# A change to a kernel

A Trainium2 kernel in raw Bass. Each change is traced through the code before it is run; then its result is given, and at the end why.

## The inputs

From the reference program:

~~~python
D_MODEL = 4096
BATCH = 1
SEQ = 256
DEPTH = 1
MLA_HEADS = 16
Q_LORA_RANK = 1024
KV_LORA_RANK = 512
QK_NOPE_DIM = 128
QK_ROPE_DIM = 64
QK_HEAD_DIM = QK_NOPE_DIM + QK_ROPE_DIM
V_HEAD_DIM = 128
MLA_WIDTH = MLA_HEADS * V_HEAD_DIM
ROPE_THETA = 10000.0
Q_BLOCK = 128
DIL_GROUPS = ((128, 1), (512, 4), (2048, 16))
N_DIL_GROUPS = 3
DSWA_HEADS_PER_GROUP = 8
DSWA_HEADS = N_DIL_GROUPS * DSWA_HEADS_PER_GROUP
DSWA_HEAD_DIM = 128
DSWA_QKV_WIDTH = DSWA_HEADS * DSWA_HEAD_DIM
DSWA_WIDTH = DSWA_HEADS_PER_GROUP * DSWA_HEAD_DIM
REL_BUCKETS = 32
REL_MAX_DISTANCE = 1024
DEEPNORM_ALPHA = (2.0 * DEPTH) ** 0.25
DEEPNORM_BETA = (8.0 * DEPTH) ** -0.25
LN_EPS = 1e-5
RMS_EPS = 1e-6
NEG_INF = -1e30
IN_SPLITS = (
    Q_LORA_RANK,
    KV_LORA_RANK + QK_ROPE_DIM,
    DSWA_QKV_WIDTH,
    DSWA_QKV_WIDTH,
    DSWA_QKV_WIDTH,
    MLA_WIDTH,
    DSWA_WIDTH,
    D_MODEL,
    D_MODEL,
)
IN_WIDTH = sum(IN_SPLITS)
DSWA_V_START = IN_OFFSETS[3]
~~~

The reference program's inputs, by name, type and shape:

~~~text
x: float32 [1, 256, 4096]
emb_ln_g: float32 [4096]
emb_ln_b: float32 [4096]
rel_bias: float32 [32, 24]
w_in: float32 [1, 4096, 22080]
q_a_norm_g: float32 [1, 1024]
w_q_b: float32 [1, 1024, 3072]
kv_a_norm_g: float32 [1, 512]
w_kv_b: float32 [1, 512, 4096]
w_o_mla: float32 [1, 2048, 4096]
w_o_dswa: float32 [1, 1024, 4096]
w_out: float32 [1, 4096, 4096]
ln_g: float32 [1, 4096]
ln_b: float32 [1, 4096]
~~~

## The kernel

This version passes the check below. Parts that the changes do not touch are left out, as marked.

~~~python
import numpy as np
from contextlib import ExitStack, contextmanager
import concourse.bass as bass
from concourse import mybir
F32 = mybir.dt.float32
F32R = mybir.dt.float32r
ALU = mybir.AluOpType
ACT = mybir.ActivationFunctionType
AX = mybir.AxisListType
P = 128
D = 4096
SEQ = 256
TT = SEQ // P
# ... lines 14 to 17 left out
GROUPS = ((128, 1), (512, 4), (2048, 16))
NG, GH = len(GROUPS), 8
DS_W = GH * HD
QKV_W = NG * DS_W
# ... lines 22 to 27 left out
COL_DQ = COL_KVA + KV_RANK + ROPE
COL_DK = COL_DQ + QKV_W
COL_DV = COL_DK + QKV_W
COL_GM = COL_DV + QKV_W
COL_GD = COL_GM + MLA_W
COL_RM = COL_GD + DS_W
COL_RD = COL_RM + D
RES, LEN = TT, P
NDR, NDL = 2 * RES - 1, 2 * LEN - 1
ROWLEN = NDR * NDL
PITCH = 768
CW = 512
RING = 4
XPARTS = D // CW
AHEAD = 3
Z_CUTS = (0, 2, 4, 8, 16, 24, 32)
WARM = 3
# ... lines 45 to 53 stand in the diff
def is_seven(g):
    return g % QUADS in SEVEN
def sevens_before(g):
# ... lines 57 to 85 left out
        self.slots, self.kt, self.width, self.side = slots, kt, width, side
# ... lines 87 to 90 left out
def sections():
    def full(col, per, side, w="in"):
        return Chunk(w, col, per, "h", KT // 2, 2, CW, side)
# ... lines 94 to 96 left out
    half = (KV_RANK + ROPE) // 2
    body = []
    for g in range(NG):
# ... lines 100 to 107 stand in the diff
        Section("start", None,
                [full(COL_QA, 0, "hT")]
                + [Chunk("in", COL_KVA + half * n, 0, "h", KT // 2, 2, half, s) for n, s in ((0, "qa0"), (1, "kva0"))]
                + [full(COL_QA + CW, 0, "kva1")]),
        Section("gates", None,
                [full(COL_GM, 0, "qa1")] + [full(COL_GM + CW * n, 0, f"gm{n - 1}") for n in (1, 2, 3)]),
# ... lines 114 to 116 left out
        Section("dq0", None, [full(COL_DQ, 0, "mla_last")]),
# ... lines 118 to 142 left out
def at(i, per, base):
    return base if i is None else i * per + base
# ... lines 145 to 153 left out
    for ci, c in enumerate(section.chunks):
# ... lines 155 to 157 left out
class Steps:
    def __init__(self, engine, sem):
        self.engine, self.sem, self.n, self.i, self.per = engine, sem, 0, None, 0
    def enter(self, i, per):
        self.i, self.per, self.base = i, per, self.n
    def leave(self, turns_):
        if self.i is not None:
            assert self.n - self.base == self.per, (self.sem, self.n - self.base)
            self.n = self.base + self.per * turns_
            self.i = None
    def done(self, ins):
        ins.then_inc(self.sem, 1)
        self.n += 1
    def wait(self):
        self.engine.wait_ge(self.sem, at(self.i, self.per, self.n))
# ... lines 173 to 179 left out
def z_piece_of(k):
    return [n for n, end in enumerate(Z_CUTS[1:]) if k < end][0]
def bias_dmas(head):
    return TT if head < QUAD else 1
def bias_arrivals(head):
    return 16 * sum(bias_dmas(n) for n in range(head + 1) if n % 2 == head % 2)
def program(nc, x, emb_g, emb_b, rel_bias, w_in, qa_g, w_qb, kva_g, w_kvb, w_om, w_od, w_out, ln_g, ln_b, out):
    ident_c = nc.inline_tensor(np.eye(P, dtype=np.float32), name="identity_const").ap()
# ... lines 188 to 194 stand in the diff
        base = (nc.sbuf_base + 31) // 32 * 32
        OPER = base
        RINGS = OPER + 64 * K
        R_A = RINGS + 48 * K
        R_B = R_A + 32 * K
        R_C = R_B + 16 * K
        SMALL = R_C + 32 * K
        def sb(name, at_, shape, dt=F32):
            return nc.alloc_sbuf_tensor_at(name, shape, dt, offset=at_).ap()
# ... lines 204 to 232 left out
        gm_sb = sb("gm_sb", R_C, [P, TT, MLA_W])
        kva_hi = sb("kva_hi", R_C + 16 * K, [P, KV_RANK // P, SEQ], F32R)
        kva_lo = sb("kva_lo", R_C + 20 * K, [P, KV_RANK // P, SEQ], F32R)
        qa_sb = sb("qa_sb", R_C + 24 * K, [P, TT, Q_RANK])
        q_sb = sb("q_sb", R_C + 24 * K, [P, TT, 2, QHD])
        v_sb = sb("v_sb", R_C + 27 * K, [P, TT, 2, HD])
        qn_hi = sb("qn_hi", R_C + 29 * K, [P, 2, SEQ], F32R)
        a_sb = sb("a_sb", R_C, [P, TT, CW])
        dv_sb = sb("dv_sb", R_C + 4 * K, [P, TT, CW])
        dqT = sb("dqT", R_C + 8 * K, [P, QUAD, SEQ])
# ... lines 243 to 248 stand in the diff
        o = SMALL
        ident = sb("ident", o, [P, P])
# ... lines 251 to 256 left out
        m_sb = sb("m_sb", o + 2944, [P, NG, TT * QUAD])
# ... lines 258 to 261 left out
        TAIL = o + 3328
# ... lines 263 to 282 left out
        sig_m = sb("sig_m", TAIL, [P, TT, CW])
        sig_d = sb("sig_d", TAIL + 4 * K, [P, TT, CW])
# ... lines 285 to 290 left out
        acc = [ctx.enter_context(nc.psum_tensor(f"acc{n}", [P, TT, CW], F32)) for n in range(2)]
        BK = [ctx.enter_context(nc.psum_tensor(f"bank{n}", [P, CW], F32)) for n in range(4)]
        bA, bB, bC, bD = BK
        def sem(name):
            return ctx.enter_context(nc.semaphore(name))
        w_loaded = [sem(f"w_loaded{n}") for n in range(RING)]
        w_hi_ready, w_lo_ready, slot_done, acc_free = (sem(n) for n in ("w_hi_ready", "w_lo_ready", "slot_done", "acc_free"))
        x_loaded = [sem(f"x_loaded{n}") for n in range(XPARTS)]
        consts_loaded, bias_in = sem("consts_loaded"), sem("bias_in")
        vector_step, pool_step, sqrt_ready, var_ready = (sem(n) for n in ("vector_step", "pool_step", "sqrt_ready", "var_ready"))
        gains_ps, gains_ready = sem("gains_ps"), sem("gains_ready")
        z_ready, hT_ps, hT_hi, hT_val, hT_lo = (sem(n) for n in ("z_ready", "hT_ps", "hT_hi", "hT_val", "hT_lo"))
        rows_ps, rows_ready, rows_ready2, rows_stored = (sem(n) for n in ("rows_ps", "rows_ready", "rows_ready2", "rows_stored"))
        sumsq_ready, normed, nT_ps, nT_hi, nT_val, nT_lo = (sem(n) for n in ("sumsq_ready", "normed", "nT_ps", "nT_hi", "nT_val", "nT_lo"))
        kpe_roped, kpe_ps, kpe_hi_ready, kpe_lo_ready = (sem(n) for n in ("kpe_roped", "kpe_ps", "kpe_hi_ready", "kpe_lo_ready"))
        gate_sig = sem("gate_sig")
        (q_evac, q_roped, qnT_ps, qpT_ps, knT_ps, qn_hi_ready, qp_hi_ready, kn_hi_ready, qk_lo_ready, scores, negmax, probs_ready,
         probsT_ps, probsT0, probsT1, o_ps, gated_ready, gT_ps, am_hi_ready, am_lo_ready) = (
            sem(n) for n in ("q_evac", "q_roped", "qnT_ps", "qpT_ps", "knT_ps", "qn_hi_ready", "qp_hi_ready", "kn_hi_ready",
                             "qk_lo_ready", "scores", "negmax", "probs_ready", "probsT_ps", "probsT0", "probsT1", "o_ps",
                             "gated_ready", "gT_ps", "am_hi_ready", "am_lo_ready"))
        (dT_ps, dTA_ready, dTB_ready, dscores, dnegmax, dprobs_ready, dprobsT_ps, dprobsT_ready, do_ps, do_ready,
         mdiff_ready, mexp_ready, mix_ready, bT_ps, b_hi_ready, b_lo_ready) = (
# ... lines 314 to 319 stand in the diff
            sem(n) for n in ("r_sig", "merged", "mT_ps", "mTA_ready", "mTB_ready", "m_hi", "m_lo", "h_done",
                             "ln_zeroed", "ln_raw_loaded", "ln_hi", "ln_lo", "last_ps", "last_taken", "shift_ready", "shift_ps",
# ... lines 322 to 330 stand in the diff
        out_rows = out[0].rearrange("(p t) d -> p t d", t=TT)
        weights = {"in": w_in[0], "qb": w_qb[0], "kvb": w_kvb[0], "om": w_om[0], "od": w_od[0], "out": w_out[0]}
# ... lines 333 to 337 left out
        def offsets(t, n):
            return (acc[0][:, 0, :], acc[0][:, 1, :], bA[:, :], bB[:, :], bC[:, :], acc[1][:, 0, :], acc[1][:, 1, :])[(t * LAST_BLOCKS + n) % 7]
# ... lines 340 to 351 left out
        def chunk_index(section, i, ci):
            return at(i, section.per_chunk, section.chunk0 + ci)
        def wait_slot_done(engine, section, i, n):
            engine.wait_ge(slot_done, at(i, section.per_slot, section.slot0 + n + 1))
        def wait_before_rewrite(engine, semaphore, section, i, n):
            if i is not None or section.slot0 + n >= RING:
                engine.wait_ge(semaphore, at(i, section.per_slot, section.slot0 + n - RING + 1))
# ... lines 359 to 368 left out
        def _(sp):
# ... lines 370 to 373 left out
            def quad_loads():
                for g in range(NQ):
# ... lines 376 to 379 left out
                        sp.wait_ge(slot_done, SEC["start"].per_slot - (2 if g == 2 else 0))
                    elif g >= RAWS and is_seven(g - RAWS):
# ... lines 382 to 388 stand in the diff
            for s in SECTIONS:
                if s.name == "gates":
                    quad_loads()
                with turns(nc, sp, s) as i:
                    first = [c.col if i is None else sp.snap(i * c.per + c.col) for c in s.chunks]
                    bare = [m for c, _, j, m in slots_of(s) if i is not None and j == 0 and c.col == 0]
                    for c, ci, j, n in slots_of(s):
                        if n not in bare:
                            wait_before_rewrite(sp, w_lo_ready, s, i, n + 1 if n + 1 in bare else n)
                        if s.name == "gates" and n == 3:
                            sp.wait_ge(quad_done, NQ - 1)
                        rows = weights[c.w][j * c.kt * P:(j + 1) * c.kt * P]
# ... lines 401 to 407 left out
        def _(pe):
            def product(s, i, c, ci, j, n):
                if j == 0 and (i is not None or s.chunk0 + ci >= 2):
                    pe.wait_ge(acc_free, at(i, s.per_chunk, s.chunk0 + ci - 1))
                pe.wait_ge(w_lo_ready, at(i, s.per_slot, s.slot0 + n + 1))
# ... lines 413 to 429 left out
            def direct_quad(p, q):
# ... lines 431 to 434 left out
                for i in range(2):
                    for t in range(TT):
                        if q == 0 and p:
                            if i == 0 and t == 0:
                                pe.wait_ge(p1_out, p)
# ... lines 440 to 530 left out
            def norm_pair(src, b, event):
                bank = BK[event % 2]
# ... lines 533 to 539 left out
            def mla_side(step, unit1, head1, chunks):
                if step == 1:
                    pe.wait_ge(q_roped, unit1)
                    pe.wait_ge(acc_free, chunks)
# ... lines 544 to 574 left out
                elif step == 6:
                    for hh, ready in ((0, probsT0), (1, probsT1)):
                        pe.wait_ge(ready, unit1)
                        for t in range(TT):
                            for kt in range(TT):
                                ins = pe.matmul(bD[:, (2 * hh + t) * HD:(2 * hh + t + 1) * HD], probsT[:, hh, kt, tok(t)],
                                                v_sb[:, kt, hh, :], start=kt == 0, stop=kt == TT - 1)
                    ins.then_inc(o_ps, 1)
                elif step == 7:
                    pe.wait_ge(gated_ready, unit1)
                    for hh in range(2):
# ... lines 586 to 606 stand in the diff
                            pe.wait_ge(dTB_ready, at(i, 2 * NG, 2 * g + 2))
                        for t in range(TT):
# ... lines 609 to 625 stand in the diff
                                ins = pe.matmul(bD[:, (h % 2) * SEQ + t * P:(h % 2) * SEQ + (t + 1) * P],
                                                dprobsT[:, kt * SEQ + t * P:kt * SEQ + (t + 1) * P], v,
                                                start=kt == 0, stop=kt == kw // P - 1)
                        ins.then_inc(do_ps, 1)
            def side(s, i, c, ci, j):
# ... lines 631 to 644 left out
                elif c.side == "qa1":
                    if j == 6:
                        pe.wait_ge(normed, 2)
                        pe.wait_ge(c_done, 4 * PAIRS)
# ... lines 649 to 651 left out
                    pe.wait_ge(kpe_lo_ready, 1)
                elif c.side in ("mla", "mla_kv", "mla_last"):
# ... lines 654 to 663 stand in the diff
                    if j == 8:
                        pe.wait_ge(mix_ready, at(i, 1, 1))
                    for hh in range(2):
                        for t in range(TT):
                            ins = pe.transpose(BK[j - 8][:, hh * SEQ + t * P:hh * SEQ + (t + 1) * P],
                                               o_sb[:, 0, t, 2 * (j - 8) + hh, :], ident)
                    ins.then_inc(bT_ps, 1)
                elif c.side in ("yd", "yd6", "yd_last") and j in (2, 3):
                    if j == 2:
                        pe.wait_ge(merged, at(i, 1, 1 if i is not None else 7 if c.side == "yd6" else 8))
# ... lines 674 to 680 left out
            pe.transpose(bD[:, 0:NV], vecs[:, :], ident[0:NV, 0:NV]).then_inc(gains_ps, 1)
# ... lines 682 to 684 left out
            for s in SECTIONS:
                if s.name == "gates":
                    column_pairs()
                with turns(nc, pe, s) as i:
                    for c, ci, j, n in slots_of(s):
# ... lines 690 to 698 left out
                        if c.left == "b" and j == 0:
                            pe.wait_ge(b_lo_ready, GH // 2)
# ... lines 701 to 708 left out
            def shift_to_rows(t):
                pe.wait_ge(shift_ready, t + 1)
                pe.transpose(bD[0:ROWS, tok(t)], shift_cols[:, t, 0:ROWS], ident).then_inc(shift_ps, 1)
# ... lines 712 to 730 left out
        def _(act):
# ... lines 732 to 736 left out
            def split_hi(s, i, c, n):
                act.wait_ge(w_loaded[n % RING], at(i, s.per_slot // RING * 16, ((s.slot0 + n) // RING + 1) * 16))
                wait_before_rewrite(act, slot_done, s, i, n)
                w = c.kt * c.width
                act.activation(w_hi[:, n % RING, 0:w], w_raw[:, n % RING, 0:w], ACT.Copy).then_inc(w_hi_ready, 1)
# ... lines 742 to 758 left out
            def t_high(n):
                act.wait_ge(t_made, n + 1)
                act.activation(t_hi[:, n, :, :], t_val[:, :, :], ACT.Copy).then_inc(t_hi_ready, 1)
            def quad_high(g):
                r, h = g % RAWS, g % HIS
                if g >= HIS:
                    act.wait_ge(quad_done, g - HIS + 1)
# ... lines 766 to 773 left out
                act.activation(q_hi[h][:, 0:4, :], q_raw[r][:, :, :], ACT.Copy).then_inc(q_hi_ready, 1)
                if is_seven(g):
                    act.activation(q_hi[h][:, 4:7, :], q_sum[sevens_before(g) % 2][:, :, :], ACT.Copy).then_inc(q_hi_ready, 1)
            def first_product_out(p):
# ... lines 778 to 784 stand in the diff
                    act.wait_ge(c_done, 4 * p + n)
                    act.activation(c, c, ACT.Sigmoid).then_inc(c_gated, 1)
            def column_pairs():
                for g in range(NQ):
                    p, q = g // QUADS, g % QUADS
# ... lines 790 to 796 stand in the diff
                for n in range(AHEAD):
                    split_hi(SEC["gates"], None, SEC["gates"].chunks[0], n)
                gate_pair(PAIRS - 1)
# ... lines 800 to 807 left out
            def mla_side(step, u1, h1, amd):
                if step == 1:
                    act.wait_ge(qnT_ps, u1)
                    act.activation(qn_hi[:, :, :].rearrange("p a b -> p (a b)"), bA[:, :], ACT.Copy).then_inc(qn_hi_ready, 1)
# ... lines 812 to 817 left out
                    act.activation(kn_hi[:, :, :].rearrange("p a b -> p (a b)"), bB[:, :], ACT.Copy).then_inc(kn_hi_ready, 1)
                elif step == 3:
                    for hh, bank in ((0, bD), (1, bA)):
                        act.wait_ge(negmax, h1 + hh)
                        for t in range(TT):
                            c = 2 * hh + t
                            ins = act.activation(probs[:, hh, t, :], bank[:, t * SEQ:(t + 1) * SEQ], ACT.Exp,
                                                 bias=stat[:, 8 + c:9 + c], scale=MLA_SCALE, accum_out=stat[:, 12 + c:13 + c])
                        ins.then_inc(probs_ready, 1)
                elif step == 5:
                    act.wait_ge(probsT_ps, h1 + 1)
                    act.activation(probsT[:, 1, :, :].rearrange("p a b -> p (a b)"), bC[:, :], ACT.Copy).then_inc(probsT1, 1)
                elif step == 7:
                    act.wait_ge(gT_ps, u1)
# ... lines 832 to 847 stand in the diff
            def side(s, i, c, ci, j, n):
                if (c.side, j) in T_STEPS:
# ... lines 850 to 853 left out
                elif c.side == "qa0" and j == 2:
                    act.wait_ge(rows_ps, 1)
                    half = (ROWLEN + 1) // 2
                    act.activation(rowsb[:, 0:half], bA[0:NG * GH, 0:half], ACT.Copy).then_inc(rows_ready, 1)
                elif c.side == "kva1":
                    if j == 1:
                        act.wait_ge(acc_free, 3)
# ... lines 861 to 865 left out
                    if j == 8:
                        act.wait_ge(kpe_ps, 1)
                        act.activation(kpeT[0:ROPE, :], bC[0:ROPE, 0:SEQ], ACT.Copy).then_inc(kpe_hi_ready, 1)
                elif c.side == "qa1":
                    if j == 1:
                        act.wait_ge(acc_free, 4)
# ... lines 872 to 875 left out
                        norm_val(2 * KT, j - 6, j - 4)
                elif c.side[:2] == "gm" and j == 0 and c.side != "gm3_kv":
# ... lines 878 to 884 stand in the diff
                    step = j + 4 if c.side == "mla_kv" else j
# ... lines 886 to 897 stand in the diff
                    if j == 0:
                        wait_slot_done(act, s, i, n - 1)
                        act.activation(gate_sb[:, :, :], acc[(s.chunk0 + ci - 1) % 2][:, :, :], ACT.Sigmoid).then_inc(gate_sig, 1)
                    if j == 1:
                        act.wait_ge(mdiff_ready, at(i, 1, 1))
                        act.activation(wgt[:, :, :], wgt[:, :, :], ACT.Exp).then_inc(mexp_ready, 1)
                    if j in (8, 9):
                        act.wait_ge(bT_ps, at(i, 2, j - 7))
                        act.activation(b_hi[:, bass.ds(i * QUAD + 2 * (j - 8), 2), :], BK[j - 8][:, :].rearrange("p (a b) -> p a b", a=2),
                                       ACT.Copy).then_inc(b_hi_ready, 1)
# ... lines 908 to 911 left out
                elif c.side == "rd_split" and 1 <= j:
# ... lines 913 to 915 left out
                    for b in (2 * (j - 1), 2 * (j - 1) + 1):
                        act.activation(oper_hi[:, 2 * b:2 * b + 2, :], mT[:, 2 * b:2 * b + 2, :], ACT.Copy).then_inc(m_hi, 1)
                elif c.side in ("yd", "yd6") and j == 2:
                    act.wait_ge(mT_ps, at(i, 2, 1 if i is not None else 13))
                    act.activation(mT[:, bass.ds(i * 4, 2) if i is not None else slice(24, 26), :], bA[:, :].rearrange("p (a b) -> p a b", a=2), ACT.Copy).then_inc(mTA_ready, 1)
                elif c.side == "yd_last":
                    if j in (2, 3):
                        act.wait_ge(mT_ps, 14 + j - 1)
                        k = 28 + 2 * (j - 2)
                        act.activation(oper_hi[:, k:k + 2, :], BK[j - 2][:, :].rearrange("p (a b) -> p a b", a=2), ACT.Copy).then_inc(m_hi, 1)
                elif c.side == "fin6" and j in (6, 8, 10, 12):
                    cols = slice((j - 6) // 2 * D // 4, ((j - 6) // 2 + 1) * D // 4)
                    act.wait_ge(ln_raw_loaded, 64)
                    act.activation(ln_rows_sb[:, cols], ln_raw[:, cols], ACT.Copy).then_inc(ln_hi, 1)
            act.wait_ge(gains_ps, 1)
            act.activation(gains[:, :], bD[:, 0:NV], ACT.Copy).then_inc(gains_ready, 1)
# ... lines 932 to 942 left out
            act.dma_start(relb[BUCKETS:BUCKETS + NG, :], group_c).then_inc(bias_in, 16)
# ... lines 944 to 962 left out
        def _(dve):
# ... lines 964 to 995 left out
            def evacuate(s, i, n, pieces):
                wait_slot_done(dve, s, i, n - 1)
                for dst, src in pieces:
                    ins = dve.tensor_copy(dst, src)
                ins.then_inc(acc_free, 1)
# ... lines 1001 to 1098 left out
            def silu(dst, src, sigmoids):
                dve.wait_ge(gate_sig, sigmoids)
                dve.tensor_tensor(dst, dst, src, ALU.mult).then_inc(acc_free, 1)
            def mla_side(step, unit1, head1, gate, am_h, am_l):
# ... lines 1103 to 1118 left out
                elif step == 5:
                    dve.wait_ge(probsT_ps, head1)
                    dve.tensor_copy(probsT[:, 0, :, :].rearrange("p a b -> p (a b)"), bB[:, :]).then_inc(probsT0, 1)
# ... lines 1122 to 1136 left out
            def evacuate_q(s, i, n):
# ... lines 1138 to 1142 left out
                ins.then_inc(acc_free, 1)
            def evacuate_kv(s, i, n):
# ... lines 1145 to 1147 left out
                    dve.tensor_copy(k_sb[:, t], a[:, t, :, 0])
                    ins = dve.tensor_copy(v_sb[:, t], a[:, t, :, 1])
# ... lines 1150 to 1166 stand in the diff
                        if g == 0:
                            b = bias_sb[:, h % 2, :].rearrange("p (t k) -> p t k", t=TT)[:, :, ::-1]
                        else:
                            b = bias_sb[:, h % 2, P - 1::-1].rearrange("p (a k) -> p a k", a=1).broadcast_to([P, TT, P])
                        steps.done(dve.scalar_tensor_tensor(
                            out=y, in0=BK[h % 2][:, 0:TT * kw].rearrange("p (t k) -> p t k", t=TT),
# ... lines 1173 to 1178 left out
            def side(s, i, c, ci, j, n):
                prev = acc[(s.chunk0 + ci - 1) % 2]
# ... lines 1181 to 1206 left out
                elif c.side == "qa0":
                    if j == 0:
                        evacuate(s, i, n, [(qa_sb[:, :, 0:CW], prev[:, :, :])])
                    if j == 2:
                        half = (ROWLEN + 1) // 2
                        dve.wait_ge(rows_ps, 1)
                        dve.tensor_copy(rowsb[:, half:ROWLEN], bB[0:NG * GH, 0:ROWLEN - half]).then_inc(rows_ready2, 1)
# ... lines 1214 to 1225 left out
                elif c.side in ("mla", "mla_kv", "mla_last"):
# ... lines 1227 to 1229 left out
                    unit = i if i is not None else MLA_HEADS // 2 - (1 if c.side == "mla_last" else 2)
                    cols = lambda first, w: bass.ds(i * 2 * w + first, w) if i is not None \
                        else slice(unit * 2 * w + first, unit * 2 * w + first + w)
                    heads = bass.ds(i * 2, 2) if i is not None else slice(2 * unit, 2 * unit + 2)
                    mla_side(step, unit + 1, unit * 2 + 1, lambda t, hh: gm_sb[:, t, cols(hh * HD, HD)],
# ... lines 1235 to 1252 stand in the diff
                elif c.side in ("rm", "rd_split"):
                    if j == 0:
                        dve.wait_ge(r_sig, 1 if c.side == "rm" else 2)
                        dve.sem_inc(acc_free, 1)
# ... lines 1257 to 1261 left out
                            dve.tensor_tensor(oper_lo[:, 2 * b:2 * b + 2, :], mT[:, 2 * b:2 * b + 2, :],
                                              oper_hi[:, 2 * b:2 * b + 2, :].bitcast(F32), ALU.subtract).then_inc(m_lo, 1)
# ... lines 1264 to 1276 stand in the diff
                    if c.side in ("yd", "yd6") and j == 3:
                        dve.wait_ge(mT_ps, at(i, 2, 2 if i is not None else 14))
                        dve.tensor_copy(mT[:, bass.ds(i * 4 + 2, 2) if i is not None else slice(26, 28), :], bB[:, :].rearrange("p (a b) -> p a b", a=2)).then_inc(mTB_ready, 1)
                    if c.side == "yd_last" and j in (2, 3):
                        k = 28 + 2 * (j - 2)
                        dve.wait_ge(m_hi, 13 + j)
                        dve.tensor_tensor(oper_lo[:, k:k + 2, :], BK[j - 2][:, :].rearrange("p (a b) -> p a b", a=2),
# ... lines 1284 to 1303 left out
            def rows_again(i, block0, t):
                cols = bass.ds(i * (2 * CW) + block0 * CW, CW) if i is not None else slice(block0 * CW, (block0 + 1) * CW)
                g, b = emb_rows[block0 % 2][:, 0, :], emb_rows[block0 % 2][:, 1, :]
                if t == 0:
                    dve.wait_ge(x_again[block0 % 2], at(i, 16, 16 * (block0 // 2 + 1)))
                    dve.wait_ge(emb_loaded[block0 % 2], at(i, 32, 32 * (block0 // 2 + 1)))
# ... lines 1310 to 1317 left out
            def residual(s, i, n, block0, prev):
                dve.wait_ge(slot_done, at(i, s.per_slot, s.slot0 + n))
                blocks = SEC["out"].per_chunk
                dve.wait_ge(h_done, at(i, blocks, block0 + 1))
                cols = bass.ds(i * (blocks * CW) + block0 * CW, CW) if i is not None else slice(block0 * CW, (block0 + 1) * CW)
                y = resid[:, :, cols]
                dve.scalar_tensor_tensor(out=y, in0=y, scalar=ALPHA, in1=prev[:, :, :], op0=ALU.mult,
                                         op1=ALU.add).then_inc(acc_free, 1)
                dve.wait_ge(acc_free, at(i, blocks, SEC["out0"].chunk0 + block0 + 1))
# ... lines 1327 to 1468 left out
        def _(pool):
# ... lines 1470 to 1484 left out
            def load_bias(quad, head):
                g, h = head // QUAD, head % QUAD
                b = head % 2
                first = (g * GH + quad * QUAD + h) * PITCH
                n_before = quad * NG * QUAD + head
                if n_before >= 2:
                    pool.wait_ge(dnegmax, n_before - 1)
                for t in range(TT if g == 0 else 1):
                    n = TT if g == 0 else 1
                    dst = bias_sb[:, b, t * SEQ:t * SEQ + n * P].rearrange("p (u k) -> p u k", u=n)
                    off = ROWLEN - 1 - ((n - t) * NDL + 2 * (LEN - 1))
                    src = bass.AP(tensor=bias_rows_d.tensor, offset=first + off, ap=[[1, P], [NDL, n], [1, P]])
                    pool.dma_start(dst, src).then_inc(bias_loaded[b], 16)
            pool.wait_ge(rows_ready, 1)
            pool.wait_ge(rows_ready2, 1)
            pool.wait_ge(bias_in, 64)
            pool.dma_start(bias_rows_d[:, 0:ROWLEN], rowsb[:, 0:ROWLEN]).then_inc(rows_stored, 16)
# ... lines 1502 to 1511 stand in the diff
                def one(i):
                    pool.wait_ge(acc_free, at(i, 2, chunks0))
                    rotate(q_sb[:, :, :, NOPE:QHD], qrope, q_roped, shape)
                if turns_ is None:
                    one(None)
                else:
                    with pool.Fori(0, turns_) as i:
                        steps.enter(i, POOL_STEPS["mla"])
# ... lines 1520 to 1537 stand in the diff
            pool.wait_ge(mT_ps, D // (2 * P))
            pool.memset(ln_raw[:, :], 0.0).then_inc(ln_zeroed, 1)
            for n in range(D // CW):
# ... lines 1541 to 1545 left out
                for row, vec in enumerate((emb_g, emb_b)):
# ... lines 1547 to 1555 left out
def kernel(x, emb_ln_g, emb_ln_b, rel_bias, w_in, q_a_norm_g, w_q_b, kv_a_norm_g, w_kv_b, w_o_mla, w_o_dswa, w_out,
# ... lines 1557 to 1564 left out
    for name, value in given.items():
        a = np.ascontiguousarray(value)
        arrays[f"in_{name}"] = a
        args.append(nc.dram_tensor(f"in_{name}", a.shape, mybir.dt.from_np(a.dtype), kind="ExternalInput").ap())
# ... lines 1569 to 1571 left out
~~~

## The check

Each version is built for the chip and then run in the instruction-level simulator with its race detector on. The run must end, and the outputs must be finite and agree with the reference within bounds. A version can fail by a data race, a semaphore race, a deadlock, NaN or inf, wrong values, a read of memory that it has not written, or a refusal by the build. The simulator fills memory that was never written with NaN and refuses most reads of bytes that still belong to an earlier tile.

## Change 1, to the kernel above

~~~diff
--- before.py
+++ after.py
@@ -45,9 +45,11 @@
 KT = D // P
 QUAD = CW // HD
 UNIT_Q = 2 * QHD
-PAIRS = 7
+KV_PAIRS, GATE_PAIRS = 6, 7
+PAIRS = KV_PAIRS + GATE_PAIRS
 QUADS = KT // 2
-PAIR_COL = COL_RM + CW
+PAIR_COLS = [COL_DK + 2 * CW * n for n in range(KV_PAIRS)] + [COL_RM + CW + 2 * CW * n for n in range(GATE_PAIRS)]
+K_BLOCK, V_BLOCK, RM_BLOCK, RD_BLOCK = 0, KV_PAIRS, 2 * KV_PAIRS, 2 * KV_PAIRS + GATE_PAIRS
 SEVEN = tuple(range(2, QUADS - 1, 2))
 NQ = PAIRS * QUADS
 RAWS, HIS = 4, 3
@@ -100,8 +102,6 @@
         c = g * DS_W
         if g:
             body.append(full(COL_DQ + c, CW, f"att{g - 1}"))
-        body.append(full(COL_DK + c, CW, f"qT{g}"))
-        body.append(full(COL_DV + c, CW, f"kT{g}"))
     body.append(full(COL_GD, CW, f"att{NG - 1}"))
     body.append(full(COL_DQ + CW, COL_RM - (COL_DQ + CW), "mix"))
     out = [
@@ -188,7 +188,7 @@
     rope_c = nc.inline_tensor(rope_table(), name="rope_const").ap()
     bucket_c = nc.inline_tensor(bucket_table(), name="bucket_const").ap()
     group_c = nc.inline_tensor(np.repeat(np.eye(NG, dtype=np.float32), GH, axis=1), name="group_const").ap()
-    gates_d = nc.dram_tensor("merge_gates", (2 * PAIRS, P, TT, CW), F32).ap()
+    blocks_d = nc.dram_tensor("pair_blocks", (2 * PAIRS, P, TT, CW), F32).ap()
     bias_rows_d = nc.dram_tensor("bias_rows", (NG * GH, PITCH), F32).ap()
     with ExitStack() as ctx:
         K = 1024
@@ -243,6 +243,7 @@
         dkT = sb("dkT", R_C + 12 * K, [P, QUAD, SEQ])
         o_sb = sb("o_sb", R_C + 16 * K, [P, NG, TT, QUAD, HD])
         gate_sb = sb("gate_sb", R_C + 28 * K, [P, TT, CW])
+        dk_sb = sb("dk_sb", R_C + 28 * K, [P, TT, CW])
         mT = sb("mT", R_C, [P, KT, SEQ])
         ln_raw = sb("ln_raw", R_C, [ROWS, D])
         ln_rows_sb = sb("ln_rows_sb", R_C + 16 * K, [ROWS, D], F32R)
@@ -314,6 +315,7 @@
             sem(n) for n in ("dT_ps", "dTA_ready", "dTB_ready", "dscores", "dnegmax", "dprobs_ready", "dprobsT_ps",
                              "dprobsT_ready", "do_ps", "do_ready", "mdiff_ready", "mexp_ready", "mix_ready", "bT_ps",
                              "b_hi_ready", "b_lo_ready"))
+        dk_loaded, dv_loaded = sem("dk_loaded"), sem("dv_loaded")
         bias_loaded = [sem(f"bias_loaded{n}") for n in range(2)]
         (r_sig, merged, mT_ps, mTA_ready, mTB_ready, m_hi, m_lo, h_done, ln_zeroed, ln_raw_loaded, ln_hi, ln_lo,
          last_ps, last_taken, shift_ready, shift_ps, shift_rows_ready, offsets_ps, y_done, stored) = (
@@ -322,9 +324,9 @@
                              "shift_rows_ready", "offsets_ps", "y_done", "stored"))
         q_loaded = [sem(f"q_loaded{n}") for n in range(RAWS)]
         (t_step, t_made, t_hi_ready, t_lo_ready, sum_step, sums_ready, q_hi_ready, q_lo_ready, quad_done, p1_out, u_done, c_done,
-         c_gated, gates_stored, fourth_stored, raw_free, sig_m_loaded, sig_d_loaded) = (
+         c_gated, blocks_stored, fourth_stored, raw_free, sig_m_loaded, sig_d_loaded) = (
             sem(n) for n in ("t_step", "t_made", "t_hi_ready", "t_lo_ready", "sum_step", "sums_ready", "q_hi_ready", "q_lo_ready",
-                             "quad_done", "p1_out", "u_done", "c_done", "c_gated", "gates_stored", "fourth_stored", "raw_free",
+                             "quad_done", "p1_out", "u_done", "c_done", "c_gated", "blocks_stored", "fourth_stored", "raw_free",
                              "sig_m_loaded", "sig_d_loaded"))
         emb_loaded, x_again, ln_g_loaded = ([sem(f"{name}{n}") for n in range(2)] for name in ("emb_loaded", "x_again", "ln_g_loaded"))
         x_rows = x[0].rearrange("(p t) d -> p t d", t=TT)
@@ -382,7 +384,7 @@
                         sp.wait_ge(raw_free, sevens_before(g - RAWS) + 1)
                     elif g >= RAWS:
                         sp.wait_ge(quad_done, g - RAWS + 1)
-                    rows = w_in[0][2 * q * P:(2 * q + 2) * P, PAIR_COL + p * 2 * CW:PAIR_COL + (p + 1) * 2 * CW]
+                    rows = w_in[0][2 * q * P:(2 * q + 2) * P, PAIR_COLS[p]:PAIR_COLS[p] + 2 * CW]
                     sp.dma_start(q_raw[g % RAWS].rearrange("p (a i) n -> p a (i n)", a=2),
                                  rows.rearrange("(a p) n -> p a n", p=P)).then_inc(q_loaded[g % RAWS], 16)
                 sp.wait_ge(quad_done, NQ - 2)
@@ -586,21 +588,23 @@
                         for t in range(TT):
                             ins = pe.transpose(bA[:, hh * SEQ + t * P:hh * SEQ + (t + 1) * P], gated[:, t, hh, :], ident)
                     ins.then_inc(gT_ps, 1)
-            def heads_T(src, i, j, free):
-                if j in (1, 2):
-                    if j == 1:
-                        pe.wait_ge(acc_free, free)
+            def heads_T(g, i, free):
+                pe.wait_ge(acc_free, free)
+                pe.wait_ge(dk_loaded, at(i, 16 * NG, 16 * (g + 1)))
+                for n, (src, bank) in enumerate(((dk_sb, bA), (dk_sb, bB), (a_sb, bC), (a_sb, bD))):
                     for hh in range(2):
                         for t in range(TT):
-                            h = 2 * (j - 1) + hh
-                            ins = pe.transpose(BK[j - 1][:, hh * SEQ + t * P:hh * SEQ + (t + 1) * P],
+                            h = 2 * (n % 2) + hh
+                            ins = pe.transpose(bank[:, hh * SEQ + t * P:hh * SEQ + (t + 1) * P],
                                                src[:, t, h * HD:(h + 1) * HD], ident)
                     ins.then_inc(dT_ps, 1)
             def att(g, i, j, free):
                 kw = SEQ if g == 0 else P
                 head = lambda h: at(i, NG * QUAD, g * QUAD + h)
+                if j == 1:
+                    heads_T(g, i, free)
                 for h in range(QUAD):
-                    if j == 3 * h + 1:
+                    if j == 3 * h + 3:
                         bank = BK[h % 2]
                         if h == 0:
                             pe.wait_ge(dTA_ready, at(i, 2 * NG, 2 * g + 2))
@@ -609,17 +613,17 @@
                             keys = dkT[:, h, :] if g == 0 else dkT[:, h, tok(t)]
                             ins = pe.matmul(bank[:, t * kw:(t + 1) * kw], dqT[:, h, tok(t)], keys, start=True, stop=True)
                         ins.then_inc(dscores, 1)
-                    if j == 3 * h + 3:
+                    if j == 3 * h + 5:
                         pe.wait_ge(dprobs_ready, head(h) + 1)
                         for t in range(TT):
                             for kt in range(kw // P):
                                 ins = pe.transpose(bC[:, kt * SEQ + t * P:kt * SEQ + (t + 1) * P],
                                                    dprobs[:, t * kw + kt * P:t * kw + (kt + 1) * P], ident)
                         ins.then_inc(dprobsT_ps, 1)
-                    if j == 3 * h + 4:
+                    if j == 3 * h + 6:
                         pe.wait_ge(dprobsT_ready, head(h) + 1)
                         if h == 0:
-                            pe.wait_ge(acc_free, free)
+                            pe.wait_ge(dv_loaded, at(i, 16 * NG, 16 * (g + 1)))
                         for t in range(TT):
                             for kt in range(kw // P):
                                 v = dv_sb[:, kt if g == 0 else t, h * HD:(h + 1) * HD]
@@ -654,10 +658,6 @@
                     step = j + 4 if c.side == "mla_kv" else j
                     unit = i if i is not None else MLA_HEADS // 2 - (1 if c.side == "mla_last" else 2)
                     mla_side(step, unit + 1, unit * 2 + 1, unit * 2 + SEC["mla"].chunk0)
-                elif c.side[:2] in ("qT", "kT"):
-                    if c.side[0] == "k" and j == 1:
-                        pe.wait_ge(dTA_ready, at(i, 2 * NG, 2 * int(c.side[2]) + 1))
-                    heads_T(a_sb, i, j, chunk_index(s, i, ci))
                 elif c.side[:3] == "att":
                     att(int(c.side[3]), i, j, chunk_index(s, i, ci))
                 elif c.side == "mix" and j in (8, 9):
@@ -778,7 +778,7 @@
                 act.wait_ge(quad_done, p * QUADS + QUADS - 1)
                 if p:
                     act.wait_ge(fourth_stored, 16 * p)
-                    act.wait_ge(gates_stored, 32 * p)
+                    act.wait_ge(blocks_stored, 32 * p)
                 act.activation(c_sb[0], mixed_banks(p)[0], ACT.Copy).then_inc(p1_out, 1)
             def gate_pair(p):
                 for n, c in ((1, c_sb[3]), (2, c_sb[2]), (4, c_first[:, :, :])):
@@ -790,7 +790,7 @@
                     if p and q == 1:
                         first_product_out(p - 1)
                     quad_high(g)
-                    if p and q == 2:
+                    if p > KV_PAIRS and q == 2:
                         gate_pair(p - 1)
                 first_product_out(PAIRS - 1)
                 act.wait_ge(quad_done, NQ - 1)
@@ -832,16 +832,20 @@
                     act.activation(amd, bA[:, :].rearrange("p (a b) -> p a b", a=2), ACT.Copy).then_inc(am_hi_ready, 1)
             def att(g, i, j):
                 kw = SEQ if g == 0 else P
+                if j == 2:
+                    for n, (dst, bank) in enumerate(((dkT, bA), (dqT, bC))):
+                        act.wait_ge(dT_ps, at(i, 4 * NG, 4 * g + 2 * n + 1))
+                        act.activation(dst[:, 0:2, :], bank[:, :].rearrange("p (a b) -> p a b", a=2), ACT.Copy).then_inc(dTA_ready, 1)
                 for h in range(QUAD):
                     n1 = at(i, NG * QUAD, g * QUAD + h + 1)
-                    if j == 3 * h + 1:
+                    if j == 3 * h + 3:
                         act.wait_ge(dnegmax, n1)
                         for t in range(TT):
                             ins = act.activation(dprobs[:, t * kw:(t + 1) * kw], s_sb[:, t * kw:(t + 1) * kw], ACT.Exp,
                                                  bias=stat[:, 8 + t:9 + t],
                                                  accum_out=den_sb[:, g, t * QUAD + h:t * QUAD + h + 1])
                         ins.then_inc(dprobs_ready, 1)
-                    if j == 3 * h + 3:
+                    if j == 3 * h + 5:
                         act.wait_ge(dprobsT_ps, n1)
                         w = kw // P * SEQ
                         act.activation(dprobsT[:, 0:w], bC[:, 0:w], ACT.Copy).then_inc(dprobsT_ready, 1)
@@ -878,7 +882,7 @@
                     wait_slot_done(act, s, i, n - 1)
                     k = int(c.side[2])
                     if k == 0:
-                        act.wait_ge(gates_stored, 32 * PAIRS)
+                        act.wait_ge(blocks_stored, 32 * PAIRS)
                     act.activation(gm_sb[:, :, k * CW:(k + 1) * CW], acc[(s.chunk0 + ci - 1) % 2][:, :, :],
                                    ACT.Sigmoid).then_inc(gate_sig, 1)
                 elif c.side in ("mla", "mla_kv", "mla_last"):
@@ -886,12 +890,6 @@
                     unit = i if i is not None else MLA_HEADS // 2 - (1 if c.side == "mla_last" else 2)
                     heads = bass.ds(unit * 2, 2) if i is not None else slice(2 * unit, 2 * unit + 2)
                     mla_side(step, unit + 1, unit * 2 + 1, am_hi[:, heads, :])
-                elif c.side[:2] in ("qT", "kT") and j == 1:
-                    g = int(c.side[2])
-                    e = 2 * g + (c.side[0] == "k")
-                    dst = dqT if c.side[0] == "q" else dkT
-                    act.wait_ge(dT_ps, at(i, 4 * NG, 2 * e + 1))
-                    act.activation(dst[:, 0:2, :], bA[:, :].rearrange("p (a b) -> p a b", a=2), ACT.Copy).then_inc(dTA_ready, 1)
                 elif c.side[:3] == "att":
                     att(int(c.side[3]), i, j)
                 elif c.side == "mix":
@@ -1150,17 +1148,21 @@
                 ins.then_inc(acc_free, 1)
             def att(g, s, i, j):
                 kw = SEQ if g == 0 else P
+                if j == 2:
+                    for n, (dst, bank) in enumerate(((dkT, bB), (dqT, bD))):
+                        dve.wait_ge(dT_ps, at(i, 4 * NG, 4 * g + 2 * n + 2))
+                        dve.tensor_copy(dst[:, 2:4, :], bank[:, :].rearrange("p (a b) -> p a b", a=2)).then_inc(dTB_ready, 1)
                 for h in range(QUAD):
                     head = g * QUAD + h
                     n1 = at(i, NG * QUAD, head + 1)
-                    if j == 3 * h + 4:
+                    if j == 3 * h + 6:
                         dve.wait_ge(do_ps, n1)
                         dve.tensor_copy(o_sb[:, g, :, h, :], bD[:, (h % 2) * SEQ:(h % 2 + 1) * SEQ].rearrange(
                             "p (t d) -> p t d", t=TT)).then_inc(do_ready, 1)
                 for h in range(QUAD):
                     head = g * QUAD + h
                     n1 = at(i, NG * QUAD, head + 1)
-                    if j == 3 * h + 1:
+                    if j == 3 * h + 3:
                         dve.wait_ge(dscores, n1)
                         dve.wait_ge(bias_loaded[head % 2], at(i, bias_arrivals(NG * QUAD - 2 + head % 2), bias_arrivals(head)))
                         y = s_sb[:, 0:TT * kw].rearrange("p (t k) -> p t k", t=TT)
@@ -1235,18 +1237,9 @@
                              am_hi[:, heads, :], am_lo[:, heads, :])
                     if j == 1 and c.side == "mla_kv":
                         evacuate_q(s, i, n - 1)
-                elif c.side[:2] in ("qT", "kT"):
-                    g = int(c.side[2])
-                    e = 2 * g + (c.side[0] == "k")
+                elif c.side[:3] == "att":
                     if j == 0:
                         evacuate(s, i, n, [(a_sb, prev[:, :, :])])
-                    if j == 2:
-                        dst = dqT if c.side[0] == "q" else dkT
-                        dve.wait_ge(dT_ps, at(i, 4 * NG, 2 * e + 2))
-                        dve.tensor_copy(dst[:, 2:4, :], bB[:, :].rearrange("p (a b) -> p a b", a=2)).then_inc(dTB_ready, 1)
-                elif c.side[:3] == "att":
-                    if j == 0:
-                        evacuate(s, i, n, [(dv_sb, prev[:, :, :])])
                     att(int(c.side[3]), s, i, j)
                 elif c.side == "mix":
                     merge_groups(s, i, j, prev)
@@ -1264,13 +1257,13 @@
                 elif c.side == "ym" and j == 0:
                     wait_slot_done(dve, s, i, n - 1)
                     if s.name != "merge0":
-                        dve.wait_ge(sig_m_loaded, at(i, 16, 16 if i is not None else 16 * PAIRS))
+                        dve.wait_ge(sig_m_loaded, at(i, 16, 16 if i is not None else 16 * GATE_PAIRS))
                     dve.tensor_tensor(ym, prev[:, :, :], sig_m, ALU.mult).then_inc(acc_free, 1)
                 elif c.side in ("yd", "yd6", "yd_last"):
                     if j == 0:
                         wait_slot_done(dve, s, i, n - 1)
                         if c.side != "yd_last":
-                            dve.wait_ge(sig_d_loaded, at(i, 16, 16 if i is not None else 16 * PAIRS))
+                            dve.wait_ge(sig_d_loaded, at(i, 16, 16 if i is not None else 16 * GATE_PAIRS))
                         dve.tensor_tensor(sig_d, prev[:, :, :], sig_d, ALU.mult).then_inc(acc_free, 1)
                         dve.wait_ge(acc_free, free1)
                         dve.tensor_tensor(ym, ym, sig_d, ALU.add).then_inc(merged, 1)
@@ -1502,10 +1495,13 @@
             pool.wait_ge(normed, 1)
             rotate(kva_sb[:, :, KV_RANK:KV_RANK + ROPE], ropet, kpe_roped, None)
             for p in range(PAIRS):
-                dst = gates_d[2 * p:2 * p + 2].rearrange("i p t n -> p i t n")
+                dst = blocks_d[2 * p:2 * p + 2].rearrange("i p t n -> p i t n")
                 for n, (piece, c) in enumerate(((dst[:, 1, 1, :], c_sb[3]), (dst[:, 1, 0, :], c_sb[2]), (dst[:, 0, :, :], c_first[:, :, :]))):
-                    pool.wait_ge(c_gated, 3 * p + n + 1)
-                    pool.dma_start(piece, c).then_inc(gates_stored if n else fourth_stored, 16)
+                    if p < KV_PAIRS:
+                        pool.wait_ge(c_done, 4 * p + (1, 2, 4)[n])
+                    else:
+                        pool.wait_ge(c_gated, 3 * (p - KV_PAIRS) + n + 1)
+                    pool.dma_start(piece, c).then_inc(blocks_stored if n else fourth_stored, 16)
             pool.wait_ge(rows_stored, 16)
             shape = [P, TT, 2, ROPE]
             for n, (turns_, chunks0) in enumerate(((None, SEC["unit0"].chunk0 + 1), (6, SEC["mla"].chunk0 + 1), (None, SEC["mla7"].chunk0 + 1))):
@@ -1520,18 +1516,31 @@
                         one(i)
                     steps.leave(turns_)
             pool.wait_ge(am_lo_ready, MLA_HEADS // 2)
-            for quad in range(GH // QUAD):
-                for head in range(NG * QUAD):
-                    load_bias(quad, head)
+            pool.wait_ge(fourth_stored, 16 * PAIRS)
+            pool.wait_ge(blocks_stored, 32 * PAIRS)
+            units = [(quad, g) for quad in range(GH // QUAD) for g in range(NG)]
+            for u, (quad, g) in enumerate(units):
+                for h in range(QUAD):
+                    load_bias(quad, g * QUAD + h)
+                    if h == 1:
+                        if u:
+                            pool.wait_ge(do_ps, QUAD * u)
+                        else:
+                            pool.dma_start(dk_sb[:, :, :], blocks_d[K_BLOCK + 2 * g + quad]).then_inc(dk_loaded, 16)
+                        pool.dma_start(dv_sb[:, :, :], blocks_d[V_BLOCK + 2 * g + quad]).then_inc(dv_loaded, 16)
+                    if h == 2 and u + 1 < len(units):
+                        quad_, g_ = units[u + 1]
+                        pool.wait_ge(dT_ps, 4 * u + 2)
+                        if g_ == 0:
+                            pool.wait_ge(mix_ready, quad_)
+                        pool.dma_start(dk_sb[:, :, :], blocks_d[K_BLOCK + 2 * g_ + quad_]).then_inc(dk_loaded, 16)
             pool.wait_ge(mix_ready, GH // QUAD)
-            pool.wait_ge(fourth_stored, 16 * PAIRS)
-            pool.wait_ge(gates_stored, 32 * PAIRS)
-            for n in range(PAIRS):
+            for n in range(GATE_PAIRS):
                 if n:
                     pool.wait_ge(merged, n)
-                pool.dma_start(sig_d[:, :, :], gates_d[PAIRS + n]).then_inc(sig_d_loaded, 16)
+                pool.dma_start(sig_d[:, :, :], blocks_d[RD_BLOCK + n]).then_inc(sig_d_loaded, 16)
                 pool.wait_ge(acc_free, SEC["merge0"].chunk0 + 2 * n + 1)
-                pool.dma_start(sig_m[:, :, :], gates_d[n]).then_inc(sig_m_loaded, 16)
+                pool.dma_start(sig_m[:, :, :], blocks_d[RM_BLOCK + n]).then_inc(sig_m_loaded, 16)
             first = SEC["out0"].slot0
             pool.wait_ge(m_lo, KT // 2 - 2)
             pool.wait_ge(merged, D // CW)
~~~

### Trace

1. The diff in its order:
 - Constants: PAIRS goes from 7 to 13, PAIR_COLS replaces PAIR_COL, and block bases K 0, V 6, RM 12, RD 19 are added.
 - sections(): qT and kT chunks go, so the body falls from ten chunks to four (att0, att1, att2, mix).
 - DRAM: blocks_d has 26 blocks. SBUF: dk_sb sits at R_C + 28K, the bytes of gate_sb. New semaphores are dk_loaded and dv_loaded; gates_stored becomes blocks_stored.
 - SP: quad columns come from PAIR_COLS.
 - PE: heads_T now writes bA, bB, bC, bD at j == 1 of att; scores, transposes and PV move two slots later; PV waits dv_loaded.
 - ACT: gate_pair runs only for p >= 6; head copies move into att at j == 2.
 - DVE: the same move for banks bB and bD; att evacuates into a_sb; the gate counts use GATE_PAIRS.
 - Pool: pair stores wait c_done or c_gated; dk and dv loads are interleaved with load_bias; gate loads use the new bases.

2. Block indices. K pairs n = 0..2 cover 3 × 1024 = 3072 = QKV_W columns, so K is blocks 0..5 and V is blocks 6..11. Group g, quad k starts at column g·1024 + k·512, which is block 2g + k, as Pool reads. The gates start at RM + 512: blocks 12..18 are RM 1..7, and block 19 is RD 0. RM_BLOCK and RD_BLOCK agree.

3. Is c_gated still counted right? gate_pair(p - 1) runs for p = 7..12, and gate_pair(12) at the end, so pairs 6..12 give three increments each. Pool waits 3·(p - 6) + n + 1, from 1 to 21. For p = 0 Pool waits c_done 1, 2, 4, the same levels ACT's gate_pair uses per tensor. `act.wait_ge(blocks_stored, 32 * p)` and the fourth_stored wait precede p1_out of pair p. The DVE lines that refill c_sb are left out; nothing printed contradicts those counts.

4. Ring and accumulator parity. The body has 4 × 16 = 64 slots, a multiple of RING 4, and four chunks, even, so acc parity is kept across turns. The mix chunk's column is DQ + CW in turn 0 and RM in turn 1; att0 of turn 1 evacuates it as dq. This closes.

5. Slot range of att. For h = 3, scores fall at j = 12, transposes at 14, PV at 15; 16 slots exist (0..15). In PE at j = 6, PV of h = 0 precedes scores of h = 1, the same relative order as before.

6. Can heads_T overwrite a bank still being read? It begins with `pe.wait_ge(acc_free, free)`, met by the DVE evacuation at j == 0 of the same chunk. DVE's copy of bD for head 3 stands at j = 15 of the previous unit, earlier in the DVE queue, which the Trainium skill's PSUM page calls strict FIFO. bC was read by ACT before dprobsT_ready, which PE awaited. Scores wait dTA_ready and dTB_ready 2g + 2, so the four bank copies precede them. Closed.

7. a_sb and dv_sb reuse. DVE waits dT_ps 4g + 4 at j == 2, so a_sb is free by the next evacuation. dv_sb for unit u is loaded after `pool.wait_ge(do_ps, QUAD * u)`, when the PVs of unit u - 1 are done. In unit 0 the earlier owner is gm_sb, whose readers finish before am_lo_ready reaches 8.

8. dk_sb against gate_sb. The load for u + 1 waits dT_ps 4u + 2, the two dk transposes of unit u. When the next unit opens a new quad, the mix of the old quad still has to write and read gate_sb in these bytes; `pool.wait_ge(mix_ready, quad_)` covers that. The data hazard is closed, but the wait sits in the middle of the Pool queue, so its position has to be run.

9. Pool by hand. u = 0, unit (0,0): load_bias heads 0 and 1, then dk and dv; load_bias head 2 needs dnegmax >= 1; wait dT_ps 2, load dk of (0,1); load_bias head 3. All these needs are met, since PE has dk_loaded 16 and dv_loaded 16. Progress continues.

10. u = 2, unit (0,2): load_bias heads 8 and 9, wait do_ps 8, dv; load_bias head 10. Then h == 2 and u + 1 = 3 < 6, so quad_, g_ = 1, 0. Pool waits dT_ps 10, which comes, and then mix_ready >= 1. load_bias(0, 11), h = 3, stands after this wait in the same loop.

11. Can mix_ready reach 1 without head 11's bias? In att2 at j = 12, DVE takes h = 3, head = 11, n1 = 12, and executes `dve.wait_ge(bias_loaded[head % 2], at(i, bias_arrivals(NG * QUAD - 2 + head % 2), bias_arrivals(head)))` with i = 0. bias_arrivals(11) sums the odd heads: heads 1 and 3 give two DMAs each, heads 5, 7, 9, 11 one each, 8 DMAs, 128. Without head 11 the semaphore stands at 112. Only load_bias increments bias_loaded among the printed lines, and it runs on Pool.

12. Who raises mix_ready? PE waits it as `at(i, 1, 1)` at j == 8 of mix, and Pool's end wait is GH // QUAD = 2, so it counts one per quad. merge_groups, called on DVE under side "mix", stands after att2 in the DVE queue; its body is left out. A source on another engine would not escape: mix comes after att2, and PE at j = 14 of att2 waits dprobs_ready for head 11, which ACT gives only after dnegmax 12, itself behind the DVE wait. So PE stops too, and ACT stops at `act.wait_ge(dnegmax, n1)`. None of DVE, ACT and PE reaches mix.

13. The cycle is Pool waiting mix_ready >= 1, DVE waiting bias_loaded[1] >= 128, and that increment standing behind Pool's wait. It does not depend on timing. The earlier loop had nothing between load_bias calls except their own dnegmax waits.

14. Remaining places: the final Pool loads follow mix_ready 2, and their 7 trips match sig_m_loaded at 16 · GATE_PAIRS. They are never reached.

15. Weighing: bank, buffer and index checks close on printed lines, with the refill of c_sb among the unseen parts. The circular wait in the third unit of the first quad holds on every schedule, so the forecast is that the run stops there with Pool, DVE, ACT and PE all blocked.

Verdict before the run: it deadlocks (chance of passing: 3 in 100).

### Result

The version deadlocked.

~~~text
DeadlockException: Deadlock detected!
simulate(): machine quiescent with 14 timeline(s) still parked — deadlock:
  Core 0: PL waits for DVE, DVE waits for PL.
  The program has branches, so an instruction said to be still to come may never run.
  Core 0: PL is stuck at I-19185 (DMACopy, kernel.py:1536): mix_ready (Sem176) is 0 and must be >= 1. DVE I-18138 (TensorTensor, kernel.py:1364) would add 1, but comes 71 instructions after I-18012, where DVE is stuck.
  Core 0: DVE is stuck at I-18012 (TensorScalarPtr, kernel.py:1173): bias_loaded1 (Sem183) is 112 and must be >= 128. PL I-19187 (DMACopy, kernel.py:1490) would add 16, but comes 1 instruction after I-19185, where PL is stuck; 8 more instructions would add to it.
  Core 0: PE is stuck at I-10549 (Matmult, kernel.py:620): dprobs_ready 
~~~

## Trying a fix

Steps 10 to 13 found this: PL at I-19185 wants mix_ready >= 1, while DVE at I-18012 has bias_loaded1 at 112, not 128; PL's I-19187 stands behind. The message is cut at PE. The repair must issue load_bias for h = 3 before the mix_ready wait.

~~~diff
--- before.py
+++ after.py
@@ -1529,5 +1529,5 @@
                             pool.dma_start(dk_sb[:, :, :], blocks_d[K_BLOCK + 2 * g + quad]).then_inc(dk_loaded, 16)
                         pool.dma_start(dv_sb[:, :, :], blocks_d[V_BLOCK + 2 * g + quad]).then_inc(dv_loaded, 16)
-                    if h == 2 and u + 1 < len(units):
+                    if h == 3 and u + 1 < len(units):
                         quad_, g_ = units[u + 1]
                         pool.wait_ge(dT_ps, 4 * u + 2)
~~~

All twelve bias heads and the last dv load of a quad now precede the mix_ready wait, and what follows it serves only the next quad. Counts and DMA order on dk_loaded stay the same; the dT_ps wait merely comes later. Remaining risk: the run never passed the first mix, so a race there or in the left-out merge_groups could have been hidden. The printed waits make that less likely. Chance of passing: 84 in 100.

The patched version passed the check.

The pass confirms that Pool gets beyond the first mix wait once head 11's load is issued; the patched version was not run on a chip. The patch cures the fault but adds more order than needed. The four dk loads that stay within a quad (u = 0, 1, 3, 4) now also stand behind `load_bias` of h = 3 and its dnegmax wait, which gives up some look-ahead. Only the load at u = 2 had to move.

## Why change 1 failed

The rule comes from the code and the message: Pool and DVE each take their queue in order, so a wait cannot be met by work that needs a load queued behind that wait. Before the change the bias loop held no wait for the mix; its loads waited only for earlier dnegmax counts. A chip would hang too; the skill's hang page lists unsatisfiable semaphore waits as a usual cause.

The trace in hindsight. The forecast before the first run was right, and steps 10 and 11 decided it.

Step 12 could not see the left-out body of merge_groups and argued that a source on another engine would stop as well; the message settles it by naming a DVE instruction as the source. Step 3 leaned on the left-out c_sb refill lines; the patched version's pass supports those unchanged counts in the simulator. The pass also shows no second fault behind the deadlock.

To carry over. When loads for a later unit are moved ahead on one in-order queue, check that every wait placed before them can be met without the instructions still queued behind that wait, above all at the trip where the look-ahead crosses into the next outer pass.
